# A change to a kernel

A Trainium2 kernel in raw Bass. Each change is traced through the code before it is run; then its result is given, and at the end why.

## The inputs

From the reference program:

~~~python
D_MODEL = 1024
BATCH = 1
SEQ = 512
DEPTH = 1
HGRN_KDIM = 128
HGRN_VDIM = 128
HGRN_HEADS = D_MODEL // HGRN_KDIM
HGRN_WIDTH = HGRN_HEADS * HGRN_KDIM
GLA_CHUNK = 64
SG_CHUNK = 128
SG_GROUP_CH = 128
SG_GROUPS = D_MODEL // SG_GROUP_CH
SG_WIDTH = SG_GROUPS * SG_GROUP_CH
IN_SPLITS = (HGRN_WIDTH, HGRN_WIDTH, HGRN_WIDTH, HGRN_WIDTH, HGRN_WIDTH,
             SG_WIDTH, SG_WIDTH, SG_WIDTH, D_MODEL, D_MODEL)
IN_WIDTH = 5 * HGRN_WIDTH + 3 * SG_WIDTH + 2 * D_MODEL
RMS_EPS = 1e-6
LN_EPS = 1e-5
LB_FLOOR = 1e-20
DEPTH_2 = 2
GRID_W = 64
CTX_LEN = 256
N_MIXERS = 2
BLK = 128
WINDOW = 128
ROPE_BASE = 10000.0
EPS = 1e-6
NEG_INF = -1e30
A_HEADS = 16
A_KV_HEADS = 4
A_GROUP = A_HEADS // A_KV_HEADS
A_HEAD_DIM = 64
A_WIDTH = A_HEADS * A_HEAD_DIM
A_KV_WIDTH = A_KV_HEADS * A_HEAD_DIM
A_IN = A_WIDTH + 2 * A_KV_WIDTH + A_WIDTH
B_HEADS = 16
B_NOPE = 64
B_ROPE = 32
B_V = 64
B_Q_RANK = 256
B_KV_RANK = 128
B_WIDTH = B_HEADS * B_V
_drawn_inputs = setup_inputs
def setup_inputs(seed=0):
    out = dict(first_inputs(seed))
    for name, value in second_inputs(seed + 1).items():
        if name != "x":
            out[name + "_2"] = value
    return out
def setup_inputs(seed=0):
    import zlib
    import numpy as np
    out = dict(_drawn_inputs(seed))
    spreads = {}
    factors = {'gnorm_w': 3.68,
     'ln_w': 5.623,
     'ln_b': 8.0,
     'b_s': 3.073,
     'norm_g_0_2': 8.0,
     'ada_b_0_2': 3.962,
     'a_sinks_0_2': 8.0,
     'norm_g_1_2': 8.0,
     'ada_b_1_2': 5.299,
     'b_q_norm_1_2': 8.0,
     'b_kv_norm_1_2': 8.0}
    for name, (base, spread) in spreads.items():
        noise = np.random.default_rng([zlib.crc32(name.encode()), seed]).standard_normal(out[name].shape)
        drawn = base * np.exp(spread * noise) if base else spread * noise
        out[name] = __import__('jax').numpy.asarray(drawn.astype(out[name].dtype))
    for name, factor in factors.items():
        out[name] = (out[name] * factor).astype(out[name].dtype)
    return out
~~~

## The kernel

This version passes the check below. Parts that the changes do not touch are left out, as marked.

~~~python
import concourse.bass as bass
from concourse import mybir
from contextlib import ExitStack
F32 = mybir.dt.float32
F32R = mybir.dt.float32r
U8 = mybir.dt.uint8
ACT = mybir.ActivationFunctionType
ALU = mybir.AluOpType
AX = mybir.AxisListType
P = 128
D = 1024
KT = D // P
S = 512
NT = S // P
C = 256
# ... lines 16 to 18 left out
STRIP = 256
# ... lines 20 to 39 left out
B_QK = B_NOPE + B_ROPE
ALL = C + S
NC = C // P
BLK = 128
NEG_INF = -1e30
EPS = 1e-6
class Phase:
    def __init__(self, before, iters, strips, counted=True):
        self.iters, self.strips = iters, strips
        self.split = [i for i, s in enumerate(strips) if s != "ada"]
        self.n0 = before.n0 + before.iters * len(before.strips) if before else 0
# ... lines 51 to 53 left out
        self.t0 = before.t0 + before.iters * before.per if before else 0
        assert len(strips) % 2 == 0 and len(self.split) % 2 == 0
        self.last = before.strips[-2:] if before else ()
    def n(self, it, s):
        return len(self.strips) * it + (self.n0 + s)
    def k(self, it, s):
        return len(self.split) * it + (self.k0 + sum(i < s for i in self.split))
# ... lines 61 to 74 left out
def block_kernel(nc, t):
    ctx = ExitStack()
    with ctx:
# ... lines 78 to 89 left out
        w_hi = at("w_hi", [P, 2, 2048], F32R, r_w)
        w_lo = at("w_lo", [P, 2, 2048], F32R, r_w + 16 * KB)
# ... lines 92 to 122 left out
        tmp = at("tmp", [P, 4, S], F32, r_tmp)
# ... lines 124 to 197 left out
        b_hi = at("b_hi", [P, KT, S], F32R, r_h)
        b_lo = at("b_lo", [P, KT, S], F32R, r_vs)
# ... lines 200 to 216 left out
        out_tok = at("out_tok", [P, NT, D], F32, r_yb)
        f_g = at("f_g", [P, KT, S], F32, r_s)
        f_sum = at("f_sum", [P, S], F32, r_tmp + 4 * KB)
        x_again = at("x_again", [P, NT, D], F32, r_s)
        x1T = xT
        ones = at("ones", [P, P], F32, region(512))
# ... lines 223 to 234 left out
        def cols(name):
            a, n = ROW[name]
            return vec[:, a:a + n]
# ... lines 238 to 241 left out
        f_inv = at("f_inv", [P, 3, NT], F32, r_lb + 320)
# ... lines 243 to 265 left out
        ps = ctx.enter_context(nc.psum_tensor("ps", [P, 8, S], F32))
# ... lines 267 to 270 left out
        s_lo = sem("s_lo")
        s_proj = sem("s_proj")
# ... lines 273 to 277 left out
        s_free = sem("s_free")
# ... lines 279 to 404 left out
        s_bol = sem("s_bol")
# ... lines 406 to 410 left out
        s_fg = sem("s_fg")
        s_fsq = sem("s_fsq")
        s_fsum = sem("s_fsum")
        s_fstat = sem("s_fstat")
        s_finv = sem("s_finv")
        s_froot = sem("s_froot")
        s_ft = sem("s_ft")
        s_fcp = sem("s_fcp")
        s_fe = [sem("s_fe0"), sem("s_fe1")]
        s_dve = sem("s_dve")
# ... lines 421 to 423 left out
        IN = {n: i * D for i, n in enumerate(
# ... lines 425 to 432 left out
        gates.n0, gates.a0 = heads.n(PAIRS, 0), N_HEAD
        merge = Phase(gates, KT // 2, MERGE_STRIPS)
        outs = Phase(merge, KT // 4, OUT_STRIPS)
        a_q = Phase(outs, 2, ("q", "q"))
        a_kv = Phase(a_q, 1, ("k", "v"))
        a_g = Phase(a_kv, 2, ("g", "g"))
        a_out = Phase(a_g, 2, ("o", "o"))
        b_in = Phase(a_out, 1, ("cq", "kv"))
        b_in.t0 += KT // 2
        b_g = Phase(b_in, 2, ("g", "g"))
        b_v = Phase(b_g, 1, ("v", "v"), counted=False)
# ... lines 444 to 449 stand in the diff
            return 16 * min(n + 1, N_FIRST) + max(0, min(n + 1, N_HEAD) - N_FIRST) + 16 * max(0, n + 1 - N_HEAD)
        def flat(x):
            return x[:, :, :].rearrange("p h s -> p (h s)")
        def quad_blocks(i):
            return list(range(NC)) + (list(range(max(i - 1, NC), min(i + 2, NC + NT))) if i >= NC else [])
        QUADS = [(g, i) for g in range(A_KV) for i in range(NC + NT)]
        BLOCKS = [[(g, b) for b in quad_blocks(i)] for g, i in QUADS]
        FIRST = [sum(len(b) for b in BLOCKS[:x]) for x in range(A_QUADS + 1)]
# ... lines 458 to 481 left out
        def k_of(a, slot, n=STRIP):
            return a[:, slot, 0:KT * n].rearrange("p (k n) -> p k n", k=KT)
# ... lines 484 to 489 left out
        def _(sp):
# ... lines 491 to 493 left out
            sp.dma_start(k_of(raw, 0), w_in[:, :, IN[HEAD_STRIPS[0]]:IN[HEAD_STRIPS[0]] + STRIP]).then_inc(s_raw[0], 32)
            for name in tuple(ROW)[5:]:
                sp.dma_start(vec_rows[ROW[name][0]:sum(ROW[name]), :], vector(name)).then_inc(s_const, 16)
            def load(ph, it, s, src):
                n = ph.n(it, s)
                if s >= 2 or ph.last or not (isinstance(it, int) and it == 0):
# ... lines 500 to 503 left out
                    else:
                        sp.wait_ge(s_lo, ph.k(it, s) - splits + 1)
# ... lines 506 to 509 left out
            def heads_it(it, s0=0):
                for s, kind in list(enumerate(HEAD_STRIPS))[s0:]:
                    if kind == "ada":
                        if it:
                            load(heads, it, s, [(k_of(raw, s % 2), ada_cols(heads.a(it, s)))])
                        continue
                    load(heads, it, s, [(k_of(raw, s % 2), w_in[:, :, it * STRIP + IN[kind]:(it + 1) * STRIP + IN[kind]])])
# ... lines 517 to 527 left out
            for it in range(gates.iters):
                for s in range(2):
                    g = 2 * it + s
                    load(gates, it, s, [(k_of(raw, s)[:, :, h * P:(h + 1) * P],
                                         w_in[:, :, IN[n] + g * P:IN[n] + (g + 1) * P]) for h, n in enumerate(("u", "gb"))])
            def merge_it(it):
                c = it * STRIP
                for s, kind in enumerate(MERGE_STRIPS):
# ... lines 536 to 540 left out
                    if (it, s) in MERGE_LOAD:
# ... lines 542 to 546 left out
                        sp.dma_start(k_of(ada_strip_w, n % 2), ada_cols(n)).then_inc(s_aw[n % 2], 16)
# ... lines 548 to 554 left out
            for it in range(outs.iters):
                for s in range(2):
                    load(outs, it, s, [(k_of(raw, s % 2), w_out[:, :, (2 * it + s) * STRIP:(2 * it + s + 1) * STRIP])])
                    if not (it or s):
                        sp.wait_ge(s_proj, merge.t(merge.iters - 1, MERGE_STRIPS.index("pa")) + 2)
# ... lines 560 to 573 left out
            sp.wait_ge(s_free, a_g.t0)
# ... lines 575 to 601 left out
            for m in range(B_HEADS // 2):
                if m >= 2:
                    sp.wait_ge(s_lo, b_up.k0 + m - 1)
# ... lines 605 to 608 left out
                for h, n0 in ((0, 0), (1, 2 * B_ROPE)):
                    sp.dma_start(dst[:, :, h, n0:n0 + B_NOPE], src[:, :, h, 0:B_NOPE]).then_inc(s_rup[m % 2], 16)
                    for r0 in (B_NOPE - n0, B_QK - n0):
                        sp.dma_start(dst[:, :, h, r0:r0 + B_ROPE], src[:, :, h, B_NOPE:B_QK]).then_inc(s_rup[m % 2], 16)
                if m == 1:
                    sp.wait_ge(s_lo, b_v.k(0, 0) + 1)
# ... lines 615 to 618 left out
            for n in range(NT):
                for h in range(2):
                    sp.wait_ge(s_fe[h], n + 1)
                    sp.dma_start(t["out"][0, n * P:(n + 1) * P, h * S:(h + 1) * S], out_tok[:, n, h * S:(h + 1) * S]).then_inc(s_out, 16)
            sp.wait_ge(s_out, 32 * NT)
        @block.scalar
        def _(act):
            def hi(ph, it, s, used=None, c=slice(0, 2 * D)):
                act.wait_ge(s_raw[s % 2], 16 * ph.n(it, s) + 32 - 16 * (s % 2))
                done = ph.t(it, s) - 2
                if used:
                    act.wait_ge(*used)
                elif not (isinstance(done, int) and done <= 0):
                    act.wait_ge(s_proj, done)
                nc.scalar.activation(w_hi[:, ph.w(s), c], raw[:, s % 2, c], ACT.Copy).then_inc(s_hi, 1)
            act.wait_ge(s_ones, 1)
            nc.scalar.activation(x0_st[:, 2, :], ones[:, 0:NT], ACT.Sqrt).then_inc(s_warm, 1)
# ... lines 636 to 639 left out
            def hi_half(n):
                c = slice(n * D, (n + 1) * D)
                nc.scalar.activation(w_hi[:, 0, c], raw[:, 0, c], ACT.Copy).then_inc((s_hi0, s_hi)[n], 1)
# ... lines 643 to 648 left out
            nc.scalar.activation(x0_st[:, 2, :], x0_st[:, 1, :], ACT.Sqrt).then_inc(s_rs, 1)
            act.wait_ge(s_rs, 1)
            for n in range(2, NT):
                nc.scalar.activation(x_tok[:, n, :], x_tok[:, n, :], ACT.Copy, scale=x0_st[:, 2, n:n + 1]).then_inc(s_xsa, 1)
# ... lines 653 to 656 left out
            for k in range(KT):
                act.wait_ge(s_xt, k + 1)
                nc.scalar.activation(h_hi[:, k, :], ps[:, k, :], ACT.Copy, scale=cols("norm_w")[:, k:k + 1]).then_inc(s_hh, 1)
            def set_up():
                act.wait_ge(s_wst, 1)
                nc.scalar.activation(wsT[:, :, :].rearrange("p g s -> p (g s)"), ps[:, 4:6, :].rearrange("p a s -> p (a s)"), ACT.Copy).then_inc(s_wst, 1)
# ... lines 663 to 665 left out
            def head_tiles(it, first):
                sig = 13 * it
                for s, kind in enumerate(HEAD_STRIPS):
# ... lines 669 to 675 left out
                    for j in range(2):
# ... lines 677 to 679 left out
                        if it == PAIRS - 1 and tt == 8:
                            act.wait_ge(s_ln, 3)
                            nc.scalar.activation(v_rstd[:, :], v_stat[:, :, 1], ACT.Sqrt).then_inc(s_ln, 1)
                        act.wait_ge(s_proj, heads.t(it, s) + j + 1)
# ... lines 684 to 686 left out
                        if kind == "v":
                            nc.scalar.activation(a, bank, ACT.Square).then_inc(s_sig, 1)
# ... lines 689 to 692 left out
                        elif kind in ("ff", "fb"):
                            nc.scalar.activation(a, bank, ACT.Sigmoid)
                            nc.scalar.activation(b, bank, ACT.Sigmoid, scale=-1.0).then_inc(s_sig, 1)
# ... lines 696 to 699 left out
                        if first and tt == 3:
                            act.wait_ge(s_wsum, 1)
                            nc.scalar.activation(ws_sum[:, :, :].rearrange("p g s -> p (g s)"), ps[:, 4:6, :].rearrange("p a s -> p (a s)"),
                                                 ACT.Copy).then_inc(s_wsum, 1)
# ... lines 704 to 717 left out
            def gla_act(g, tt):
                if tt == 0:
                    act.wait_ge(s_ks, g + 1)
                    act.wait_ge(s_y, g + 1)
                    nc.scalar.activation(kb[:, :, :], kb_new[:, :, :], ACT.Copy).then_inc(s_kcopy, 1)
# ... lines 723 to 726 left out
                    nc.scalar.activation(a_diag[:, :, :, :].rearrange("p h n s -> p (h n s)"),
                                         ps[:, 2:4, :].rearrange("p a s -> p (a s)"), ACT.Copy).then_inc(s_gcp_act, 1)
# ... lines 729 to 777 left out
            def merge_act(it):
                for s, kind in enumerate(MERGE_STRIPS):
# ... lines 780 to 792 left out
                    for j in range(2):
                        if kind in ("ma", "mb"):
                            act.wait_ge(s_proj, merge.t(it, s) + j + 1)
                            act.wait_ge(s_free, merge.t(it, s) + j - 1)
                            nc.scalar.activation(tmp[:, 2 * x + j, :], ps[:, j, :], ACT.Sigmoid).then_inc(s_sigm, 1)
            for it in range(0, merge.iters):
                merge_act(it)
            def merged_hi(*tiles):
                for k in tiles:
                    act.wait_ge(s_m, k // 2 + 1)
                    nc.scalar.activation(h_hi[:, k, :], merged[:, k, :], ACT.Copy).then_inc(s_mh, 1)
            act.wait_ge(s_proj, merge.t(merge.iters - 1, merge.split[1]) + 2)
# ... lines 805 to 808 left out
            for k in range(KT):
                act.wait_ge(s_xt, KT + k + 1)
                nc.scalar.activation(xT[:, k, :], ps[:, 2 + k % 4, :], ACT.Copy).then_inc(s_xe, 1)
# ... lines 812 to 815 left out
            for k in range(KT):
                act.wait_ge(s_ct, k + 1)
                nc.scalar.activation(xcT[:, k, :], ps[:, 6 + k % 2, 0:C], ACT.Copy).then_inc(s_ctx, 1)
            act.wait_ge(s_in2, 16)
            for n in range(NC):
                nc.scalar.activation(c_junk[:, :], c_tok[:, n, :], ACT.Square, accum_out=c_st[:, 0, n:n + 1]).then_inc(s_csq, 1)
# ... lines 822 to 824 left out
            def mod_hi(i, k, n, high, layer, o):
                shift = ada[:, 48 * layer + 2 * k + o:48 * layer + 2 * k + o + 1]
                src, scale = tmp[:, 2 + i % 2, 0:n], mods[:, o, k:k + 1]
# ... lines 828 to 832 left out
                nc.scalar.activation(high, src, ACT.Identity, scale=scale, bias=shift).then_inc(s_mhi, 1)
            def x_square(k):
                act.wait_ge(s_free, outs.t0 + k + 1)
                if k >= 3:
                    act.wait_ge(s_xsum, k - 1)
                nc.scalar.activation(tmp[:, k % 2, :] if k else x_sq1[:, :], x1T[:, k, :], ACT.Square).then_inc(s_xsq, 1)
# ... lines 839 to 844 left out
            nc.scalar.activation(c_st[:, 2, :], c_st[:, 1, :], ACT.Sqrt).then_inc(s_croot, 1)
# ... lines 846 to 858 left out
            nc.scalar.activation(x_st[:, 2, :, :], x_st[:, 1, :, :], ACT.Sqrt).then_inc(s_xroot, 1)
# ... lines 860 to 863 left out
            def gate_sig(ph, it, s, j, ctx_):
                act.wait_ge(s_proj, ph.t(it, s) + j + 1)
# ... lines 866 to 871 left out
            def a_stage(g, piece):
                if piece == 0:
                    if g >= 2:
                        act.wait_ge(s_asc, 4 * (NC + NT) * (g - 1))
                    nc.scalar.activation(kh_sk[g][:, :], k_all[:, g, :], ACT.Copy).then_inc(s_akh, 1)
                else:
# ... lines 878 to 880 left out
                    nc.scalar.activation(heads_of[r, :, half, :], q_all[r, 2 * g:2 * g + 2, :], ACT.Copy).then_inc(s_aqh, 1)
            seq = order([a_q, a_kv, a_g, a_out])
            for n, (ph, it, s) in enumerate(seq):
# ... lines 884 to 895 left out
                if ph is a_g:
                    for j in range(2):
                        gate_sig(ph, it, s, j, True)
                        if (it, s, j) == (1, 1, 0):
                            act.wait_ge(s_lo, a_out.k(0, 0) + 1)
# ... lines 901 to 908 left out
            def a_even(x, c):
# ... lines 910 to 912 left out
                nc.scalar.activation(turned_a(x, c)[:, :], ps[:, TURN_A[c % 3], :], ACT.Copy).then_inc(s_aph, 1)
            def a_split(g):
# ... lines 915 to 917 left out
                for k in (2 * g, 2 * g + 1):
                    nc.scalar.activation(a_hi(k), q_all[:, k, :], ACT.Copy).then_inc(s_agh, 1)
# ... lines 920 to 938 left out
            def e_square(k):
                act.wait_ge(s_free, a_out.t0 + k + 1)
# ... lines 941 to 946 left out
            def e_square_ctx(k):
                act.wait_ge(s_free, a_out.t0 + k + KT // 2 + 1)
                act.wait_ge(s_esum, k - 2 if k < 6 else k + 1)
                nc.scalar.activation(e_csq[:, k % 2, :], xcT[:, k, :], ACT.Square).then_inc(s_esq, 1)
# ... lines 951 to 960 left out
            nc.scalar.activation(e_st[:, 2, 0:NT], e_st[:, 1, 0:NT], ACT.Sqrt).then_inc(s_eroot, 1)
            hi(b_in, 0, 0)
            e_square_ctx(5)
            for n, k in enumerate(B_ORDER):
# ... lines 965 to 969 left out
                if n == 6:
                    act.wait_ge(s_proj, b_in.t0)
                if n == 7:
                    act.wait_ge(s_einv, 2)
                    nc.scalar.activation(e_st[:, 2, NT:NT + NC], e_st[:, 1, NT:NT + NC], ACT.Sqrt).then_inc(s_eroot, 1)
                mod_hi(2 * KT + n, k, S, h_hi[:, k, :], 1, 0)
            for j in range(2):
                act.wait_ge(s_free, b_in.t0 + j + 1)
                nc.scalar.activation(q_sq[:, j, :], cq[:, j, :], ACT.Square).then_inc(s_qsq, 1)
# ... lines 979 to 983 left out
            nc.scalar.activation(q_st[:, 2, :], q_st[:, 1, :], ACT.Sqrt).then_inc(s_qroot, 1)
            act.wait_ge(s_free, b_in.t0 + 3)
            nc.scalar.activation(kv_sq[:, :], ckv[:, :], ACT.Square).then_inc(s_kvsq, 1)
            for j in range(2):
                act.wait_ge(s_mt, 4 * KT + j + 1)
                nc.scalar.activation(cq_hi[:, j, :], ps[:, 6 + j, :], ACT.Copy).then_inc(s_mhi, 1)
            hi(b_g, 0, 1)
            act.wait_ge(s_kvinv, 1)
            nc.scalar.activation(kv_st[:, 2, :], kv_st[:, 1, :], ACT.Sqrt).then_inc(s_kvroot, 1)
            def up_hi(m):
# ... lines 994 to 997 left out
                nc.scalar.activation(w_hi[:, m % 2, c], raw[:, m % 2, c], ACT.Copy).then_inc(s_hi, 1)
            seq = order([b_g])
            for n, (ph, it, s) in enumerate(seq):
                if n + 1 == len(seq):
                    hi(b_v, 0, 0, None, slice(0, UP))
                elif n:
                    hi(*seq[n + 1])
# ... lines 1005 to 1008 left out
                if n == 0:
                    act.wait_ge(s_mt, 4 * KT + 3)
                    nc.scalar.activation(ckv_hi[:, :], ps[:, 6:8, :].rearrange("p a s -> p (a s)")[:, 0:ALL], ACT.Copy).then_inc(s_mhi, 1)
            def b_exp(x, u):
                act.wait_ge(s_bmax, 4 * x + u + 1)
                n = 4 * x + u
                nc.scalar.activation(prob_b[n % 8][:, :], prob_b[n % 8][:, :], ACT.Exp, bias=m_neg[:, n:n + 1], scale=-1.0,
                                     accum_out=p_sum[:, n:n + 1]).then_inc(s_bexp, 1)
            def b_copy(c):
# ... lines 1018 to 1021 left out
                nc.scalar.activation(turned_b(x, b)[:, :], ps[:, 4 + c % 2, :], ACT.Copy).then_inc(s_bcp, 1)
            def b_split(j):
# ... lines 1024 to 1026 left out
                nc.scalar.activation(b_hi[:, j, :], g_lat[:, j, :], ACT.Copy).then_inc(s_boh, 1)
            def b_high(m, part):
                if part < 2:
                    act.wait_ge(s_up, 4 * m + part + 1)
                    tk, n = (slice(0, C), C) if part else (slice(C, ALL), S)
                    for h in (2 * m, 2 * m + 1):
                        r = nope_rows(h)
                        last = nc.scalar.activation(k_bh[h % 4][r, tk], ps[r, up_bank(m, part), 0:n], ACT.Copy)
                    last.then_inc(s_kbh, 1)
                else:
                    h = 2 * m + part - 2
                    act.wait_ge(s_upe, 4 * m + part + 1 if m else 2 * part - 3)
                    nc.scalar.activation(q_bh[h % 4][:, :], raw_query(h)[:, :], ACT.Copy).then_inc(s_qbh, 1)
            def v_odd(nv):
                act.wait_ge(s_vp, nv + 1)
                nc.scalar.activation(vb[:, nv % B_KEYS, nv // B_KEYS * S:(nv // B_KEYS + 1) * S], ps[:, 2 + nv % 4, :],
                                     ACT.Copy).then_inc(s_vba, 1)
            hi(b_v, 0, 1, (s_proj, b_v.t0), slice(0, UP))
            v_odd(1)
            v_odd(3)
            act.wait_ge(s_free, b_v.t0 - 1)
            for h in range(2):
                nc.scalar.activation(k_bh[h][rope_rows(h), :], k_bh[2][slice(B_NOPE, P), :].bitcast(F32), ACT.Copy)
# ... lines 1050 to 1058 left out
            for x in range(B_QUADS + 1):
# ... lines 1060 to 1066 left out
                        b_high(x // 2 + 1, 2 * (x % 2) + (b > 0))
                if x < B_QUADS:
                    b_exp(x, 3)
                if x % 2 and x + 3 < B_QUADS:
                    up_hi((x + 3) // 2)
                if x % 2 and x >= 3:
                    b_split((x - 3) // 2)
                if x == B_QUADS - 2:
                    hi(b_out, 0, 0, (s_bsc, 4 * (B_QUADS - 2)))
# ... lines 1076 to 1099 stand in the diff
                pool.wait_ge(s_hi, (ph.k(it, s) if k is None else k) + 1)
                for a in range(c.start, c.stop, S):
                    p = slice(a, min(a + S, c.stop))
                    last = nc.gpsimd.tensor_tensor(w_lo[:, ph.w(s), p], raw[:, s % 2, p], w_hi[:, ph.w(s), p].bitcast(F32),
                                                   ALU.subtract)
                last.then_inc(s_lo, 1)
            nc.gpsimd.memset(cT[:, :], 0.0).then_inc(s_czero, 1)
            nc.gpsimd.memset(ones[:, :], 1.0).then_inc(s_ones, 1)
            for n in range(2):
                c = slice(n * D, (n + 1) * D)
                pool.wait_ge((s_hi0, s_hi)[n], 1)
                nc.gpsimd.tensor_tensor(w_lo[:, 0, c], raw[:, 0, c], w_hi[:, 0, c].bitcast(F32),
                                        ALU.subtract).then_inc((s_lo0, s_lo)[n], 1)
# ... lines 1113 to 1119 left out
            def split_y(g):
                pool.wait_ge(s_ybh, g + 1)
                nc.gpsimd.tensor_tensor(yb_lo[:, g, :], tmp[:, 3, :], yb_hi[:, g, :].bitcast(F32), ALU.subtract).then_inc(s_ybl, 1)
# ... lines 1123 to 1134 left out
            for it in range(0, merge.iters):
                for x, s in enumerate(merge.split[1:]):
# ... lines 1137 to 1222 left out
            def b_split(j):
                pool.wait_ge(s_boh, j + 1)
                nc.gpsimd.tensor_tensor(b_lo[:, j, :], g_lat[:, j, :], b_hi[:, j, :].bitcast(F32), ALU.subtract).then_inc(s_bol, 1)
# ... lines 1226 to 1250 left out
        def _(dve):
            v = nc.vector
            chain = {"n": 0}
            def link(ins):
                chain["n"] = chain["n"] + 1
                ins.then_inc(s_dve, 1)
                dve.wait_ge(s_dve, chain["n"])
# ... lines 1258 to 1260 left out
            v.reciprocal(x0_st[:, 1, :], x0_st[:, 1, :]).then_inc(s_ms, 1)
# ... lines 1262 to 1326 left out
            def gla_norm(g):
# ... lines 1328 to 1330 left out
                v.reciprocal(g_ms[:, 1, :], g_ms[:, 0, :]).then_inc(s_gms, 1)
            def gla_out(g):
                dve.wait_ge(s_gla, 13 * g + 13)
                gate = y_a[:, bass.ds(2 * g, 2), :]
                v.scalar_tensor_tensor(kb[:, :, :], ps[:, 4:6, :], cols("gnorm_w"), gate, ALU.mult, ALU.mult).then_inc(s_gcp_dve, 1)
# ... lines 1336 to 1338 left out
            def norm_v():
# ... lines 1340 to 1345 left out
                v.reciprocal(v_stat[:, :, 1], v_rstd[:, :]).then_inc(s_ln, 1)
# ... lines 1347 to 1625 left out
            st = ps[:, 2, 4 * NT:6 * NT].rearrange("p (n a) -> p n a", a=2)
# ... lines 1627 to 1646 left out
            for it in range(a_q.iters):
                for s in range(2):
                    for j in range(2):
                        m = 4 * it + 2 * s + j
                        dve.wait_ge(s_proj, a_q.t(it, s) + j + 1)
# ... lines 1652 to 1656 left out
            for j in range(2):
                dve.wait_ge(s_proj, a_kv.t(0, 0) + j + 1)
# ... lines 1659 to 1661 left out
                v.tensor_copy(tmp[:, 2 * j, 0:C], ps[:, 2 * j + 1, 0:C]).then_inc(s_kk, 1)
                dve.wait_ge(s_kk, j + 1)
                dve.sem_inc(s_free, 1)
            for j in range(2):
                dve.wait_ge(s_proj, a_kv.t(0, 1) + j + 1)
# ... lines 1667 to 1710 left out
            def a_inverse(x):
                u = 4 * x
                dve.wait_ge(s_asums, x + 1)
                v.reciprocal(r_inv[:, u:u + 4], r_inv[:, u:u + 4]).then_inc(s_ainv, 1)
# ... lines 1715 to 1724 left out
            dve.wait_ge(s_free, a_out.t0)
# ... lines 1726 to 1757 left out
            def add_lat(k):
                dve.wait_ge(s_proj, a_out.t0 + k + 1)
                return v.scalar_tensor_tensor(x1T[:, k, :], ps[:, 2 * (k % 2), :], ada_a[:, 2, k, 0:1], x1T[:, k, :], ALU.mult, ALU.add)
            def add_ctx(k):
                dve.wait_ge(s_proj, a_out.t0 + k + 1 + (KT // 2 if k >= KT // 2 else 0))
                return v.scalar_tensor_tensor(xcT[:, k, :], ps[:, 2 * (k % 2) + 1, 0:C], ada_a[:, 2, k, 1:2], xcT[:, k, :],
                                              ALU.mult, ALU.add)
            def e_inverse(c, n0, n):
                st = ps[:, 5, c + 2 * n:c + 3 * n]
                link(v.tensor_reduce(st, ps[:, 5, c:c + 2 * n].rearrange("p (a c) -> p c a", a=2), AX.X, ALU.add))
                link(v.tensor_scalar(st, st, 1.0 / D, EPS, ALU.mult, ALU.add))
                v.reciprocal(e_st[:, 1, n0:n0 + n], st).then_inc(s_einv, 1)
            for k in range(KT):
# ... lines 1771 to 1776 left out
                if k == 3:
                    ada_b = modulation(1, "norm_g_1_2")
# ... lines 1779 to 1801 left out
            for j in range(2):
                dve.wait_ge(s_proj, b_in.t0 + j + 1)
# ... lines 1804 to 1806 left out
            st = ps[:, 4, 2 * NT:3 * NT]
            link(v.tensor_reduce(st, ps[:, 4, 0:2 * NT].rearrange("p (a c) -> p c a", a=2), AX.X, ALU.add))
            link(v.tensor_scalar(st, st, 1.0 / B_QR, EPS, ALU.mult, ALU.add))
            v.reciprocal(q_st[:, 1, :], st).then_inc(s_qinv, 1)
            dve.wait_ge(s_proj, b_in.t0 + 3)
            v.tensor_copy(ckv[:, C:ALL], ps[:, 2, :])
            v.tensor_copy(ckv[:, 0:C], ps[:, 0, 0:C]).then_inc(s_free, 1)
            dve.wait_ge(s_proj, b_in.t0 + 4)
# ... lines 1815 to 1823 left out
            st = ps[:, 5, NT + NC:2 * (NT + NC)]
            link(v.tensor_scalar(st, ps[:, 5, 0:NT + NC], 1.0 / B_KVR, EPS, ALU.mult, ALU.add))
            v.reciprocal(kv_st[:, 1, :], st).then_inc(s_kvinv, 1)
# ... lines 1827 to 1894 left out
            def b_max(x, u):
# ... lines 1896 to 1900 left out
                v.tensor_tensor_reduce(out=prob_b[n % 8][:, :], in0=src, in1=no_mask[:, 0:1].to_broadcast([P, ALL]),
                                       scale=-float(B_QK) ** -0.5, scalar=-NEG_INF, op0=ALU.add, op1=ALU.min,
                                       accum_out=m_neg[:, n:n + 1]).then_inc(s_bmax, 1)
            def b_inverse(x):
                dve.wait_ge(s_bexp, 4 * x + 4)
                v.reciprocal(r_inv[:, 4 * x:4 * x + 4], p_sum[:, 4 * x:4 * x + 4]).then_inc(s_binv, 1)
# ... lines 1907 to 1914 left out
            for x in range(B_QUADS + 2):
                for u in range(4):
                    if x < B_QUADS:
                        b_max(x, u)
                    if x == 0 and u < 3:
                        key_rope((3, 2, 3)[u], u > 0)
                    if u == 1 and x >= 2:
                        b_done(x - 2)
                    if u == 1 and 1 <= x <= B_QUADS:
# ... lines 1924 to 1949 stand in the diff
            pe.wait_ge(s_ones, 1)
            pe.wait_ge(s_sq, 1)
            for n in range(20):
                mm(ps[:, 6, 0:P], ones[:, :], ones[:, :], start=True, stop=True)
            pe.wait_ge(s_const, N_CONST)
            nc.tensor.transpose(ps[:, 7, P:P + 2 * GCH], ln_rows[0:2 * GCH, :], ident[0:2 * GCH, 0:2 * GCH])
            nc.tensor.transpose(ps[:, 7, 0:VROWS], vec_rows[0:VROWS, :], ident[0:VROWS, 0:VROWS]).then_inc(s_vt, 1)
            for a in range(2):
                pe.wait_ge(s_xsd, a + 1)
# ... lines 1959 to 1971 left out
            def first_tile():
                pe.wait_ge(s_ones, 1)
                pe.wait_ge(s_lo0, 1)
                wh, wl = k_of(w_hi, 0), k_of(w_lo, 0)
                for k in range(KT):
                    if k == KT // 2:
                        pe.wait_ge(s_lo, 1)
                    pe.wait_ge(s_hl, k + 1)
                    mm(ps[:, 0, :], wh[:, k, 0:P], h_hi[:, k, :], start=(k == 0), stop=False)
                    mm(ps[:, 0, :], wh[:, k, 0:P], h_lo[:, k, :], start=False, stop=False)
                    last = mm(ps[:, 0, :], wl[:, k, 0:P], h_hi[:, k, :], start=False, stop=(k == KT - 1))
                last.then_inc(s_proj, 1)
            def weight_sums():
                pe.wait_ge(s_wst, 2)
                for a in range(2):
                    last = mm(ps[:, 4 + a, :], ones[:, :], wsT[:, 4 * a:4 * a + 4, :].rearrange("p g s -> p (g s)"), start=True, stop=True)
                last.then_inc(s_wsum, 1)
            def project(ph, it, s, j, tok, xh=h_hi, xl=h_lo, ready=None):
                pe.wait_ge(s_lo, ph.k(it, s) + 1)
                t0 = ph.t(it, s) + j
                if not (isinstance(t0, int) and t0 < 2):
                    pe.wait_ge(s_free, t0 - 1)
                wh, wl = k_of(w_hi, ph.w(s)), k_of(w_lo, ph.w(s))
                if tok:
                    for n in range(2):
                        tk = slice((2 * j + n) * P, (2 * j + n + 1) * P)
                        out = ps[:, j, n * STRIP:(n + 1) * STRIP]
                        for k in range(KT):
                            mm(out, h_hi[:, k, tk], wh[:, k, :], start=(k == 0), stop=False)
                            mm(out, h_hi[:, k, tk], wl[:, k, :], start=False, stop=False)
                            last = mm(out, h_lo[:, k, tk], wh[:, k, :], start=False, stop=(k == KT - 1))
                else:
                    c = slice(j * P, (j + 1) * P)
                    for k in range(KT):
                        if ready:
                            pe.wait_ge(ready[0], ready[1] + k + 1)
                        mm(ps[:, j, :], wh[:, k, c], xh[:, k, :], start=(k == 0), stop=False)
                        mm(ps[:, j, :], wh[:, k, c], xl[:, k, :], start=False, stop=False)
                        last = mm(ps[:, j, :], wl[:, k, c], xh[:, k, :], start=False, stop=(k == KT - 1))
                last.then_inc(s_proj, 1)
            def ada_strip(ph, it, s, bank):
# ... lines 2013 to 2015 left out
                w = k_of(raw, s % 2)
# ... lines 2017 to 2192 left out
            def project2(ph, it, s, j, lat, ctx_, c, kt=KT, k_n=STRIP, ready=None):
                pe.wait_ge(s_lo, ph.k(it, s) + 1)
                pe.wait_ge(s_free, ph.t(it, s) + j - 1)
                wh, wl = k_of(w_hi, s % 2, k_n), k_of(w_lo, s % 2, k_n)
# ... lines 2197 to 2203 left out
                last.then_inc(s_proj, 1)
# ... lines 2205 to 2210 left out
            def weigh3(out, ph, s, c, x, k, kt=KT, k_n=STRIP):
                wh, wl = k_of(w_hi, s % 2, k_n), k_of(w_lo, s % 2, k_n)
# ... lines 2213 to 2218 left out
            pe.wait_ge(s_lo, a_q.k(0, 0) + 1)
            pe.wait_ge(s_mlo, KT)
            pe.wait_ge(s_free, outs.t0 + KT)
# ... lines 2222 to 2238 left out
            for j in range(2):
# ... lines 2240 to 2242 left out
                last.then_inc(s_proj, 1)
# ... lines 2244 to 2248 left out
            for j in range(2):
                pe.wait_ge(s_lo, a_kv.k(0, 1) + 1)
                pe.wait_ge(s_free, a_kv.t(0, 1) + j - 1)
                wh, wl = k_of(w_hi, 1), k_of(w_lo, 1)
# ... lines 2253 to 2260 left out
                last.then_inc(s_proj, 1)
            both(a_g)
            def a_scores(x, h):
# ... lines 2264 to 2270 left out
                else:
                    pe.wait_ge(s_free, a_out.t0 - 1 + u)
# ... lines 2273 to 2323 left out
            for it in range(2):
                for s in range(2):
                    for j in range(2):
                        pe.wait_ge(s_lo, a_out.k(it, s) + 1)
                        pe.wait_ge(s_free, a_out.t(it, s) + j - 1)
                        wh, wl, c = k_of(w_hi, s), k_of(w_lo, s), slice(j * P, (j + 1) * P)
# ... lines 2330 to 2338 left out
                        last.then_inc(s_proj, 1)
            def out_ctx(m):
                s, j = m // 2 % 2, m % 2
                if m >= 6:
                    pe.wait_ge(s_free, a_out.t0 + m + KT // 2 - 1)
                wh, wl, c = k_of(w_hi, s), k_of(w_lo, s), slice(j * P, (j + 1) * P)
# ... lines 2345 to 2350 left out
                last.then_inc(s_proj, 1)
# ... lines 2352 to 2359 left out
            e_stat(NT, tmp[:, (KT - 1) % 2, :], NT).then_inc(s_estat, 1)
# ... lines 2361 to 2365 left out
            pe.wait_ge(s_lo, b_in.k(0, 0) + 1)
            pe.wait_ge(s_free, b_in.t0 - 1)
            for n, k in enumerate(B_ORDER):
                pe.wait_ge(s_mlo, 2 * KT + n + 1)
                for j in range(2):
                    o, wh, wl, c = ps[:, j, :], k_of(w_hi, 0), k_of(w_lo, 0), half(j)
# ... lines 2372 to 2374 left out
                    if n == KT - 1:
                        last.then_inc(s_proj, 1)
# ... lines 2377 to 2384 left out
            pe.wait_ge(s_free, b_in.t0)
            pe.wait_ge(s_lo, b_in.k(0, 1) + 1)
# ... lines 2387 to 2395 left out
            for j in range(2):
                pe.wait_ge(s_free, b_in.t0 + j + 1)
                for k in range(KT):
                    last = weigh3(ps[:, j, 0:C], b_in, 1, half(j, B_ROPE), HC, k, k_n=B_KVR + B_ROPE)
                last.then_inc(s_proj, 1)
# ... lines 2401 to 2419 left out
            def up(m, part):
                s, j = m % 2, part % 2
                bank = ps[:, up_bank(m, part), :]
                if part == 0:
                    pe.wait_ge(s_lo, (b_up.k0 + m if m else b_v.k(0, 1)) + 1)
                if m:
                    pe.wait_ge(s_upe, 4 * m + part)
                elif part == 2:
                    pe.wait_ge(s_free, b_v.t0)
                if part >= 2:
                    for k in range(2):
# ... lines 2431 to 2433 left out
                        last = mm(bank, w_lo[:, s, c], cq_hi[:, k, :], start=False, stop=(k == 1))
                else:
# ... lines 2436 to 2438 left out
                    mm(o, w_hi[:, s, c], ckv_hi[:, tk], start=True, stop=False)
                    mm(o, w_hi[:, s, c], ckv_lo[:, tk], start=False, stop=False)
                    last = mm(o, w_lo[:, s, c], ckv_hi[:, tk], start=False, stop=True)
                last.then_inc(s_up, 1)
            for nv in range(2 * B_KEYS):
# ... lines 2444 to 2447 left out
                if i == 0:
                    pe.wait_ge(s_lo, (b_up.k0 if s else b_v.k(0, 0)) + 1)
# ... lines 2450 to 2453 left out
                mm(out, ckv_hi[:, tk], v_cols(w_hi, s), start=True, stop=False)
                mm(out, ckv_hi[:, tk], v_cols(w_lo, s), start=False, stop=False)
                mm(out, ckv_lo[:, tk], v_cols(w_hi, s), start=False, stop=True).then_inc(s_vp, 1)
# ... lines 2457 to 2505 left out
            for x in range(B_QUADS + 1):
# ... lines 2507 to 2511 left out
                        up(x // 2 + 1, 2 * (x % 2) + (b > 0))
                    if b < 4 and x < B_QUADS:
                        b_scores(x, 2 + b // 2)
                if x < B_QUADS - 1:
                    b_scores(x + 1, 0)
                    b_scores(x + 1, 1)
                if x:
                    for b in range(B_KEYS):
# ... lines 2520 to 2548 stand in the diff
    i = np.arange(P)
    masks = np.zeros((7, P, P), np.float32)
    for l in range(7):
        b = 2 ** l
        masks[l] = (i[:, None] // (2 * b) == i[None, :] // (2 * b)) & (i[:, None] // b != i[None, :] // b)
    row, col = np.arange(S) // 64, np.arange(S) % 64
    def rotary(dim, heads, ahead=0):
        nf = dim // 4
# ... lines 2557 to 2560 left out
        cos = np.concatenate([np.ones((ahead, S), np.float32), np.cos(ang).T])
# ... lines 2562 to 2572 left out
OUT_SHAPE = (1, S, D)
# ... lines 2574 to 2588 left out
~~~

## The check

Each version is built for the chip and then run in the instruction-level simulator with its race detector on. The run must end, and the outputs must be finite and agree with the reference within bounds. A version can fail by a data race, a semaphore race, a deadlock, NaN or inf, wrong values, a read of memory that it has not written, or a refusal by the build. The simulator fills memory that was never written with NaN and refuses most reads of bytes that still belong to an earlier tile. The race detector takes semaphore waits and drains, with what follows from them, as order. Queue order serves between TensorE's matmuls and transposes, except in the row-tile case below; on another engine it does not order a compute instruction's write after an earlier compute instruction's read, whatever the distance. It also counts as data races, when nothing orders them, two engines on one PSUM bank and 32-partition quadrant, reads included; two matmuls from different row tiles of one tiling mode into one bank and quadrant; and two Pool instructions in which different Q7 cores both read or both write the same 16 partitions, the cores being counted from each operand's start partition. A wait on an engine's compute instruction covers its earlier compute instructions. Most reads of SBUF or PSUM bytes last written under another tensor's name are refused, padding included.

## Change 1, to the kernel above

~~~diff
--- before.py
+++ after.py
@@ -444,6 +444,8 @@
         b_up = Phase(b_v, B_HEADS // 4, ("up", "up"), counted=False)
         b_out = Phase(b_up, 2, ("o", "o"))
         b_out.n0 -= B_HEADS // 2
+        LAST = [(k, slice(0, S)) for k in range(KT - 2)]
+        LAST += [(k, slice(h * C, (h + 1) * C)) for h in range(2) for k in (KT - 2, KT - 1)]
         def evacuated(n):
             return n + 2 * (n >= N_HEAD)
         def ada_count(n):
@@ -1076,24 +1078,29 @@
             hi(b_out, 0, 1, (s_bsc, 4 * B_QUADS))
             b_split(KT - 1)
             nc.scalar.activation(f_inv[:, 0, :], ones[:, 0:NT], ACT.Sqrt)
-            for k in range(KT):
-                if k in (2, 4):
-                    hi(b_out, 1, k // 2 - 1)
-                if k == NT + 1:
+            def f_scale(h):
+                n0, n1 = 2 * h, 2 * h + 2
+                act.wait_ge(s_finv, h + 1)
+                nc.scalar.activation(f_inv[:, 2, n0:n1], f_inv[:, 1, n0:n1], ACT.Sqrt).then_inc(s_froot, 1)
+                act.wait_ge(s_froot, h + 1)
+                act.wait_ge(s_fcp, NT)
+                for n in range(n0, n1):
+                    half = out_tok[:, n, 0:S]
+                    nc.scalar.activation(half, half, ACT.Copy, scale=f_inv[:, 2, n:n + 1]).then_inc(s_fe[0], 1)
+            for i, (k, c) in enumerate(LAST):
+                if i in (2, 4):
+                    hi(b_out, 1, i // 2 - 1)
+                if i == NT + 1:
                     act.wait_ge(s_ft, 1)
                     for n in range(NT):
                         nc.scalar.activation(out_tok[:, n, 0:S], ps[:, 2 + n, :], ACT.Copy).then_inc(s_fcp, 1)
-                act.wait_ge(s_free, b_out.t0 + k + 1)
+                act.wait_ge(s_free, b_out.t0 + i + 1)
                 if k >= 3:
                     act.wait_ge(s_fsum, k - 2)
-                nc.scalar.activation(tmp[:, k % 2, :] if k else f_sum[:, :], x1T[:, k, :], ACT.Square).then_inc(s_fsq, 1)
-            act.wait_ge(s_finv, 1)
-            nc.scalar.activation(f_inv[:, 2, :], f_inv[:, 1, :], ACT.Sqrt).then_inc(s_froot, 1)
-            act.wait_ge(s_froot, 1)
-            act.wait_ge(s_fcp, NT)
-            for n in range(NT):
-                half = out_tok[:, n, 0:S]
-                nc.scalar.activation(half, half, ACT.Copy, scale=f_inv[:, 2, n:n + 1]).then_inc(s_fe[0], 1)
+                nc.scalar.activation(tmp[:, k % 2, c] if k else f_sum[:, :], x1T[:, k, c], ACT.Square).then_inc(s_fsq, 1)
+                if i == len(LAST) - 2:
+                    f_scale(0)
+            f_scale(1)
         @block.gpsimd
         def _(pool):
             def lo(ph, it, s, c=slice(0, 2 * D), k=None):
@@ -1924,26 +1931,30 @@
                         b_inverse(x - 1)
                     if x < B_QUADS - 2 and (x % 2, u) in UP_AT:
                         up(x // 2 + 1, UP_AT[x % 2, u])
-            for k in range(KT):
-                dve.wait_ge(s_proj, b_out.t0 + k + 1)
-                v.scalar_tensor_tensor(x1T[:, k, :], ps[:, k % 2, :], ada_b[:, 2, k, 0:1], x1T[:, k, :],
+            def f_scale(h):
+                dve.wait_ge(s_fstat, h + 1)
+                st = ps[:, 4 + h, 16 * h + 4:16 * h + 6]
+                link(v.tensor_reduce(st, ps[:, 4 + h, 16 * h:16 * h + 4].rearrange("p (a n) -> p n a", a=2), AX.X, ALU.add))
+                link(v.tensor_scalar(st, st, 1.0 / D, EPS, ALU.mult, ALU.add))
+                v.reciprocal(f_inv[:, 1, 2 * h:2 * h + 2], st).then_inc(s_finv, 1)
+                dve.wait_ge(s_froot, h + 1)
+                dve.wait_ge(s_ft, h + 2)
+                for n in range(2 * h, 2 * h + 2):
+                    v.tensor_scalar(out_tok[:, n, S:2 * S], ps[:, (6, 7, 2, 3)[n], :], f_inv[:, 2, n:n + 1], None, ALU.mult).then_inc(s_fe[1], 1)
+            for i, (k, c) in enumerate(LAST):
+                dve.wait_ge(s_proj, b_out.t0 + i + 1)
+                v.scalar_tensor_tensor(x1T[:, k, c], ps[:, k % 2, c], ada_b[:, 2, k, 0:1], x1T[:, k, c],
                                        ALU.mult, ALU.add).then_inc(s_free, 1)
-                dve.wait_ge(s_free, b_out.t0 + k + 1)
-                v.tensor_scalar(f_g[:, k, :], x1T[:, k, :], cols("final_g_2")[:, k:k + 1], None, ALU.mult).then_inc(s_fg, 1)
+                dve.wait_ge(s_free, b_out.t0 + i + 1)
+                v.tensor_scalar(f_g[:, k, c], x1T[:, k, c], cols("final_g_2")[:, k:k + 1], None, ALU.mult).then_inc(s_fg, 1)
                 if 1 <= k < KT - 1:
-                    dve.wait_ge(s_fsq, k + 1)
+                    dve.wait_ge(s_fsq, i + 1)
                     if k >= 2:
                         dve.wait_ge(s_fsum, k - 1)
-                    v.tensor_tensor(f_sum[:, :], f_sum[:, :], tmp[:, k % 2, :], ALU.add).then_inc(s_fsum, 1)
-            dve.wait_ge(s_fstat, 1)
-            st = ps[:, 4, 2 * NT:3 * NT]
-            link(v.tensor_reduce(st, ps[:, 4, 0:2 * NT].rearrange("p (a n) -> p n a", a=2), AX.X, ALU.add))
-            link(v.tensor_scalar(st, st, 1.0 / D, EPS, ALU.mult, ALU.add))
-            v.reciprocal(f_inv[:, 1, :], st).then_inc(s_finv, 1)
-            dve.wait_ge(s_froot, 1)
-            dve.wait_ge(s_ft, 2)
-            for n in range(NT):
-                v.tensor_scalar(out_tok[:, n, S:2 * S], ps[:, (6, 7, 2, 3)[n], :], f_inv[:, 2, n:n + 1], None, ALU.mult).then_inc(s_fe[1], 1)
+                    v.tensor_tensor(f_sum[:, c], f_sum[:, c], tmp[:, k % 2, c], ALU.add).then_inc(s_fsum, 1)
+                if i == len(LAST) - 2:
+                    f_scale(0)
+            f_scale(1)
         @block.tensor
         def _(pe):
             mm = nc.tensor.matmul
@@ -2520,29 +2531,48 @@
                         b_weigh(x - 1, b)
                     b_spread(x - 1)
             pe.wait_ge(s_bmax, 4 * B_QUADS)
-            def f_turn(k):
-                pe.wait_ge(s_fg, k + 1)
+            def f_turn(i):
+                k, c = LAST[i]
+                pe.wait_ge(s_fg, i + 1)
                 if k == NT:
                     pe.wait_ge(s_fcp, 2)
-                for n in range(NT):
+                for n in range(c.start // P, c.stop // P):
                     bank = 2 + n if k < NT else (6, 7, 2, 3)[n]
                     last = nc.tensor.transpose(ps[:, bank, k % NT * P:(k % NT + 1) * P], f_g[:, k, n * P:(n + 1) * P], ident[:, :])
                 if k % NT == NT - 1:
                     last.then_inc(s_ft, 1)
-            for k in range(KT):
-                it, s, j = k // 4, k // 2 % 2, k % 2
-                project(b_out, it, s, j, False, b_hi, b_lo, (s_bol, 0) if k == 0 else None)
-                if k:
-                    f_turn(k - 1)
-            pe.wait_ge(s_fsum, KT - 2)
-            pe.wait_ge(s_fcp, NT)
-            for n in range(NT):
-                mm(ps[:, 4, n:n + 1], f_sum[:, n * P:(n + 1) * P], ones[:, 0:1], start=True, stop=True)
-            pe.wait_ge(s_fsq, KT)
-            for n in range(NT):
-                last = mm(ps[:, 4, NT + n:NT + n + 1], tmp[:, (KT - 1) % 2, n * P:(n + 1) * P], ones[:, 0:1], start=True, stop=True)
-            last.then_inc(s_fstat, 1)
-            f_turn(KT - 1)
+            def f_stats(h):
+                pe.wait_ge(s_fsum, KT - 2 + h)
+                pe.wait_ge(s_fcp, NT)
+                for n in range(2):
+                    mm(ps[:, 4 + h, 16 * h + n:16 * h + n + 1], f_sum[:, (2 * h + n) * P:(2 * h + n + 1) * P], ones[:, 0:1], start=True, stop=True)
+                pe.wait_ge(s_fsq, KT + 2 * h)
+                for n in range(2):
+                    last = mm(ps[:, 4 + h, 16 * h + 2 + n:16 * h + 3 + n], tmp[:, 1, (2 * h + n) * P:(2 * h + n + 1) * P], ones[:, 0:1],
+                              start=True, stop=True)
+                last.then_inc(s_fstat, 1)
+            def half_tile(i):
+                k, c = LAST[i]
+                s, j = k // 2 % 2, k % 2
+                pe.wait_ge(s_lo, b_out.k(1, s) + 1)
+                pe.wait_ge(s_free, b_out.t0 + i - 1)
+                wh, wl, o = k_of(w_hi, s), k_of(w_lo, s), slice(j * P, (j + 1) * P)
+                for x in range(KT):
+                    mm(ps[:, j, c], wh[:, x, o], b_hi[:, x, c], start=(x == 0), stop=False)
+                    mm(ps[:, j, c], wh[:, x, o], b_lo[:, x, c], start=False, stop=False)
+                    last = mm(ps[:, j, c], wl[:, x, o], b_hi[:, x, c], start=False, stop=(x == KT - 1))
+                last.then_inc(s_proj, 1)
+            for i, (k, c) in enumerate(LAST):
+                if k < KT - 2:
+                    project(b_out, k // 4, k // 2 % 2, k % 2, False, b_hi, b_lo, (s_bol, 0) if k == 0 else None)
+                else:
+                    half_tile(i)
+                if i == len(LAST) - 2:
+                    f_stats(0)
+                if i:
+                    f_turn(i - 1)
+            f_stats(1)
+            f_turn(len(LAST) - 1)
 NSPLIT_H = sum(s != "ada" for s in HEAD_STRIPS)
 def tables():
     import numpy as np
~~~

### Trace

1. The hunks in order.
 - `LAST`: entries i=0..5 are (k=i, 0:512); i=6 is (6, 0:256), i=7 is (7, 0:256), i=8 is (6, 256:512), i=9 is (7, 256:512). `len(LAST) - 2` is 8.
 - ACT: squares run over `LAST` into `tmp[:, k % 2, c]`. `f_scale(h)` does the root and scales `out_tok[:, n, 0:S]` for two n. It uses s_finv, s_froot, s_fcp and s_fe[0].
 - DVE: residual add, `f_g` and `f_sum` run by piece. `f_scale(h)` works in bank 4+h and reads banks 6, 7 (h=0) or 2, 3 (h=1). It uses s_fstat, s_ft and s_fe[1].
 - PE: `f_turn(i)`, `f_stats(h)` and `half_tile(i)` use banks 0 to 7, s_proj, s_fstat and s_ft.

2. Projection and evacuation counts. s_proj rises once per i, so DVE's `b_out.t0 + i + 1` names piece i. s_free rises once per i as well.
 - For i<6, `project` waits s_free t0+i-1, as before, since k=i.
 - `half_tile(6)` writes bank 0 after t0+5, which is the evacuation of i=4 (bank 0). i=7 writes bank 1 after t0+6 (i=5, bank 1).
 - i=8 writes bank 0 columns 256:512 after t0+7, when DVE has read i=6 from bank 0. i=9 writes bank 1 after t0+8 (i=7).
 - So no TensorE write meets a DVE read in banks 0 and 1.

3. Does `start=True` in i=8 harm i=6, which shares bank 0? The Trainium skill's PSUM page says that first_mm clears the bits of the whole bank but not the data, and that it endangers a group still open. The i=6 group has closed with `stop=(x == KT - 1)` and has been evacuated. No harm.

4. Weights in `half_tile`. k=6,7 give s=1 and j=0,1; the wait is `b_out.k(1, 1) + 1` on s_lo, as `project` would take. It reads `k_of(w_hi, s)` where `project` reads `ph.w(s)`. The body of `w` is left out. The strips ("o","o") are two split strips, and `a_out`, with the same strips, is read with plain s. Nothing printed contradicts slot 1. The whole of `b_hi` and `b_lo` was already awaited at k=0, through s_bol 1..8. Slices of 256 columns in `b_hi[:, x, c]` and `ps[:, j, c]` agree.

5. f_sum and tmp counters. DVE adds for 1<=k<7: i=1..5 bring s_fsum to 1..5, i=6 to 6, i=8 to 7; i=7 and i=9 add nothing. s_fsq is i+1.
 - ACT i=6 waits s_fsum 4, the k=4 add that read tmp slot 0. i=7 waits 5, the k=5 add that read slot 1.
 - i=8 waits only 4. Is that too low, with i=6's square in the same slot? i=8 writes `tmp[:, 0, 256:512]`, whose last reader is the k=4 add; i=6 used 0:256. The ranges are disjoint. i=9 waits 5 for slot 1's upper half, last read by k=5.
 - DVE i=8 waits s_fsum 5 while the count is 6. It reads `f_sum[:, 256:512]`, last written by the k=5 add, which is count 5. Ordered.
 - DVE i=6 waits s_fsq 7 and i=8 waits 9: the right squares.

6. f_stats. h=0 waits s_fsum 6 (i=6, lower half final) and s_fsq 8 (i=7, lower half of k=7). h=1 waits 7 and 10. `tmp[:, 1, ...]` is slot (KT-1)%2. Columns for h=0 are 0, 1 and 2, 3 of bank 4; for h=1 they are 16, 17 and 18, 19 of bank 5. DVE reduces 0:4 or 16:20 with a=2, so element n adds f_sum's and k=7's sums, and writes 4:6 or 20:22. Every column read was written. Each matmul is a group by itself, so the repeated clears do no damage.

7. Banks 4 and 5 held transposes of k<4, evacuated by ACT at i==5. `f_stats` waits `s_fcp, NT`, all four copies. Could `f_stats(1)` collide with DVE's `f_scale(0)` arithmetic? The former writes bank 5, the latter works in bank 4. No shared bank. DVE touches bank 5 only after s_fstat 2, and PE writes it no more.

8. Transposes. `f_turn(i)` waits s_fg i+1, counted per piece. i=4, 5 write n=0..3 into banks 6, 7, 2, 3, after s_fcp 2 freed banks 2 and 3. i=6, 7 give n=0, 1 (banks 6, 7); i=8, 9 give n=2, 3 (banks 2, 3). s_ft rises at k%4==3: i=3 gives 1, i=7 gives 2, i=9 gives 3. ACT's wait of 1 at i=5 stands. DVE's h+2 means 2 for banks 6, 7 complete and 3 for banks 2, 3 complete. While DVE reads 6 and 7, PE writes only banks 0 to 3 and 5. No collision.

9. Does the early `f_scale(0)` close a cycle? PE at i=8: half_tile(8), f_stats(0), f_turn(7). half_tile(8) needs s_free t0+7. f_stats(0) needs DVE i=6 and ACT i=7, which depend on s_proj up to t0+8 only. f_turn(7) needs s_fg 8.
 - DVE i=8 needs s_proj t0+9 and s_fsq 9. ACT does the i=8 square before its own `f_scale(0)`, on s_free t0+9, which DVE gives before that wait.
 - DVE `f_scale(0)` gets s_fstat 1, gives s_finv 1, gets s_froot 1 from ACT, and s_ft 2 from f_turn(7), which waits on neither.
 - PE i=9 needs s_free t0+8, f_turn(8) needs s_fg 9; both are earlier. Then DVE i=9, ACT i=9 (s_free t0+10, s_fsum 5), f_stats(1), f_turn(9) on s_fg 10, and `f_scale(1)` follow in a line. No cycle.

10. Statistics in SBUF. DVE writes `f_inv[:, 1, 0:2]` then 2:4; ACT reads each after s_finv 1 or 2 and writes `f_inv[:, 2, ...]`, waiting on its own s_froot before using it as scale. The VectorE page of the Trainium skill warns that a same-engine read of a fresh result needs a semaphore; `act.wait_ge(s_froot, h + 1)` supplies it on ACT, and `link` supplies it between the DVE steps. The reciprocal reads st after the second `link`.

11. Output. s_fe[0] and s_fe[1] still rise in order n=0..3, once each, so SP's `s_fe[h], n + 1` names the right block. ACT's in-place scale follows its copy through s_fcp 4. Does DVE writing `out_tok[:, 0:2, S:2S]` before half_tile(9) ends touch its operands? out_tok lies in r_yb, while b_hi, b_lo, w and f_g lie in r_h, r_vs, r_w and r_s. ACT already wrote other halves of out_tok at i=5. The region allocations are left out, but the names are distinct.

12. x1T and f_g: each half is updated by DVE, s_free t0+i+1 guards both the ACT square and DVE's own `f_g`, and halves are disjoint. `f_sum` is filled whole at k=0 under its own name; tmp slots 0 and 1 are read only after squares under the name tmp, in exactly the halves written.

13. Weighing: counters, banks and halves all agree and no fault appears. The riskiest new access is DVE reading banks 6 and 7 and writing bank 4 while PE still runs; it is closed by `dve.wait_ge(s_ft, h + 2)` and by `4 + h` giving the second statistics their own bank. The remaining doubt is the unseen `w`. The forecast is that the version passes.

Verdict before the run: it passes the check (chance of passing: 93 in 100).

### Result

The version passed the check. It also gave the right result on a Trainium2 chip.

## Why change 1 passed

A near version failed with a data race:

~~~text
PsumBankConflict: PSUM bank conflict (core 0): PE WRITE(ps) and the earlier DVE WRITE(ps) both use PSUM bank 4, partitions 0-31, and nothing orders them: the earlier instruction is DVE instruction #1537 and engine PE is only synchronized with DVE instructions through #1535.
Prior Instruction I-6305 : DVE TensorScalarPtr wait:S[s_dve]>=164 out=[dt.float32@ps_set+2052:[[4096, 128], [1, 2]]] in=[dt.float32@ps_set+2052:[[4096, 128], [1, 2]], 0.0009765625, 0.000001] op0=AluOpType.mult reverse0=False op1=AluOpType.add reverse1=False apply_transpose=False is_tensor_scalar_addr=False is_scalar_tensor_tensor=False is_tensor_tensor_scan=False negate_second_output=False  update:S[s_dve]++1
[cut]
~~~

From that version to this one:

~~~diff
--- before.py
+++ after.py
@@ -1934,6 +1934,6 @@
             def f_scale(h):
                 dve.wait_ge(s_fstat, h + 1)
-                st = ps[:, 4, 16 * h + 4:16 * h + 6]
-                link(v.tensor_reduce(st, ps[:, 4, 16 * h:16 * h + 4].rearrange("p (a n) -> p n a", a=2), AX.X, ALU.add))
+                st = ps[:, 4 + h, 16 * h + 4:16 * h + 6]
+                link(v.tensor_reduce(st, ps[:, 4 + h, 16 * h:16 * h + 4].rearrange("p (a n) -> p n a", a=2), AX.X, ALU.add))
                 link(v.tensor_scalar(st, st, 1.0 / D, EPS, ALU.mult, ALU.add))
                 v.reciprocal(f_inv[:, 1, 2 * h:2 * h + 2], st).then_inc(s_finv, 1)
@@ -2546,8 +2546,8 @@
                 pe.wait_ge(s_fcp, NT)
                 for n in range(2):
-                    mm(ps[:, 4, 16 * h + n:16 * h + n + 1], f_sum[:, (2 * h + n) * P:(2 * h + n + 1) * P], ones[:, 0:1], start=True, stop=True)
+                    mm(ps[:, 4 + h, 16 * h + n:16 * h + n + 1], f_sum[:, (2 * h + n) * P:(2 * h + n + 1) * P], ones[:, 0:1], start=True, stop=True)
                 pe.wait_ge(s_fsq, KT + 2 * h)
                 for n in range(2):
-                    last = mm(ps[:, 4, 16 * h + 2 + n:16 * h + 3 + n], tmp[:, 1, (2 * h + n) * P:(2 * h + n + 1) * P], ones[:, 0:1],
+                    last = mm(ps[:, 4 + h, 16 * h + 2 + n:16 * h + 3 + n], tmp[:, 1, (2 * h + n) * P:(2 * h + n + 1) * P], ones[:, 0:1],
                               start=True, stop=True)
                 last.then_inc(s_fstat, 1)
~~~

The change splits the last two tiles by columns, so DVE finishes the first half's statistics while PE is still working. The place most easily broken is the PSUM bank of those statistics. Before its two `f_sum` matmuls `f_stats(1)` waits only on `s_fsum` (7) and `s_fcp`. Those tie PE to DVE's add of piece i=8, which DVE issues before `f_scale(0)`. The wait on `s_fsq` (10), which through ACT's square of i=9 and `s_free` does follow `f_scale(0)`'s arithmetic, comes only after these two matmuls. The later `f_turn(9)` wait on `s_fg` comes after `f_stats(1)`. Nothing therefore orders the two `f_sum` matmuls of `f_stats(1)` after DVE's `tensor_reduce`, `tensor_scalar` and `reciprocal` on the first.

The line that keeps it right is `ps[:, 4 + h, ...]` in both functions: the second half writes bank 5 while DVE is in bank 4.

The near version kept bank 4 for both halves, in columns 0 to 5 and 16 to 21. Its message names bank 4, a PE write and an earlier DVE write, `TensorScalarPtr` with 0.0009765625 (1/1024) and 0.000001, two elements wide at element 2052 of a partition of `ps`, which is column 4 of bank 4 (4 * 512 + 4): this is `link(v.tensor_scalar(st, st, 1.0 / D, EPS, ...))`. The PE write is one of `f_stats(1)`'s two `f_sum` matmuls. Disjoint columns do not help: the checker, as its message shows, and the Trainium skill's PSUM page both go by bank and 32-partition quadrant.

The trace in hindsight. The forecast was right. Step 7 decided it: "bank 5, the latter works in bank 4" is the separation that the near version lacked. Step 8's "PE writes only banks 0 to 3 and 5" covers the output reads of banks 6 and 7.

Recounted: s_fsum ends at 7 through i=8, s_fsq waits are 8 and 10, s_ft reaches 1, 2, 3 after i=3, 7, 9, and s_free waits for i=6 to 9 are t0+5 to t0+8.

Step 4 rested on the left-out body of `w`, and step 11 on left-out region allocations; the pass settles both for the simulator, and the chip run gave the right result.

To carry over. When a statistic is split so that one half is reduced by VectorE while TensorE computes the next, check that the halves sit in different PSUM banks or that a wait orders them; separate columns of one bank are not enough.
